# A change to a kernel

A Trainium2 kernel in Tile for eight cores. Each change is traced through the code before it is run; then its result is given, and at the end why.

## The inputs

From the reference program:

~~~python
D_MODEL = 1024
BATCH = 1
SEQ = 256
DEPTH = 2
HEAD_DIM = 64
N_ATTN_HEADS = D_MODEL // HEAD_DIM
N_DIFF_HEADS = N_ATTN_HEADS // 4
DIL_GROUPS = ((128, 1), (512, 4), (2048, 16))
HEADS_PER_DIL = (N_ATTN_HEADS - N_DIFF_HEADS) // len(DIL_GROUPS)
N_DIL_HEADS = HEADS_PER_DIL * len(DIL_GROUPS)
DIL_WIDTH = N_DIL_HEADS * HEAD_DIM
DIFF_QK_DIM = HEAD_DIM // 2
DIFF_QK_WIDTH = N_DIFF_HEADS * 2 * DIFF_QK_DIM
DIFF_V_WIDTH = N_DIFF_HEADS * HEAD_DIM
ATTN_IN_WIDTH = 3 * DIL_WIDTH + 2 * DIFF_QK_WIDTH + DIFF_V_WIDTH
ATTN_SPLITS = [DIL_WIDTH, 2 * DIL_WIDTH, 3 * DIL_WIDTH,
               3 * DIL_WIDTH + DIFF_QK_WIDTH, 3 * DIL_WIDTH + 2 * DIFF_QK_WIDTH]
BLOCK = 128
HGRN_HEADS = 8
HGRN_EXPAND = 128
HGRN_FORGET_DIM = HGRN_HEADS * HGRN_EXPAND
HGRN_VDIM = D_MODEL // HGRN_HEADS
HGRN_CHUNK = 64
HGRN_IN_WIDTH = 2 * HGRN_FORGET_DIM + 2 * D_MODEL
D_FF = 2816
N_EXPERTS = 8
TOP_K = 2
D_FF_EXPERT = 3584
N_EVEN = (DEPTH + 1) // 2
N_ODD = DEPTH // 2
def setup_float32(seed: int = 0) -> dict:
    key = jax.random.key(0)
    ks = iter(jax.random.split(key, 40))
    nrm = lambda shape, scale: jax.random.normal(next(ks), shape, F32) * scale
    gain = lambda shape: 1.0 + nrm(shape, 0.02)
    D, E, O = D_MODEL, N_EVEN, N_ODD
    return {
        "x": nrm((BATCH, SEQ, D), 1.0),
        "attn_norm": gain((E, D)),
        "attn_w_in": nrm((E, D, ATTN_IN_WIDTH), D ** -0.5),
        "dil_q_gain": gain((E, HEAD_DIM)),
        "dil_k_gain": gain((E, HEAD_DIM)),
        "diff_q_gain": gain((E, DIFF_QK_DIM)),
        "diff_k_gain": gain((E, DIFF_QK_DIM)),
        "diff_lambda_q1": nrm((E, DIFF_QK_DIM), 0.1),
        "diff_lambda_k1": nrm((E, DIFF_QK_DIM), 0.1),
        "diff_lambda_q2": nrm((E, DIFF_QK_DIM), 0.1),
        "diff_lambda_k2": nrm((E, DIFF_QK_DIM), 0.1),
        "diff_out_gain": gain((E, HEAD_DIM)),
        "attn_w_out": nrm((E, D, D), D ** -0.5),
        "ffn_norm": gain((E, D)),
        "ffn_w_gate": nrm((E, D, D_FF), D ** -0.5),
        "ffn_w_up": nrm((E, D, D_FF), D ** -0.5),
        "ffn_w_down": nrm((E, D_FF, D), D_FF ** -0.5),
        "hgrn_norm": gain((O, D)),
        "hgrn_w_in": nrm((O, D, HGRN_IN_WIDTH), D ** -0.5),
        "hgrn_lb_logits": nrm((DEPTH, HGRN_FORGET_DIM), 0.5),
        "hgrn_out_gain": gain((O, HGRN_VDIM)),
        "hgrn_w_out": nrm((O, D, D), D ** -0.5),
        "moe_norm": gain((O, D)),
        "moe_w_router": nrm((O, D, N_EXPERTS), D ** -0.5),
        "moe_w_gate": nrm((O, N_EXPERTS, D, D_FF_EXPERT), D ** -0.5),
        "moe_w_up": nrm((O, N_EXPERTS, D, D_FF_EXPERT), D ** -0.5),
        "moe_w_down": nrm((O, N_EXPERTS, D_FF_EXPERT, D), D_FF_EXPERT ** -0.5),
    }
def setup_float32(seed=0):
    import zlib
    import numpy as np
    out = dict(_drawn_inputs(seed))
    spreads = {}
    factors = {'dil_q_gain': 3.86,
     'dil_k_gain': 2.762,
     'diff_q_gain': 3.966,
     'diff_k_gain': 3.127,
     'diff_lambda_q1': 2.787,
     'diff_lambda_k1': 8.0,
     'diff_out_gain': 2.781,
     'hgrn_out_gain': 2.766,
     'ffn_norm': 3.067,
     'moe_norm': 3.418}
    for name, (base, spread) in spreads.items():
        noise = np.random.default_rng([zlib.crc32(name.encode()), seed]).standard_normal(out[name].shape)
        drawn = base * np.exp(spread * noise) if base else spread * noise
        out[name] = __import__('jax').numpy.asarray(drawn.astype(out[name].dtype))
    for name, factor in factors.items():
        out[name] = (out[name] * factor).astype(out[name].dtype)
    return out
def setup_inputs():
    return {k: jnp.asarray(v).astype(jnp.bfloat16) for k, v in setup_float32(0).items()}
~~~

## The kernel

This version passes the check below. Parts that the changes do not touch are left out, as marked.

~~~python
import contextlib
import math
import numpy as np
import ml_dtypes
import concourse.bass as bass
from concourse import mybir
from concourse.kernels.custom_comms.mesh import tile_mesh_allgather_device, tile_mesh_alltoall_device
F32 = mybir.dt.float32
F16 = mybir.dt.float16
BF = mybir.dt.bfloat16
I32 = mybir.dt.int32
U16 = mybir.dt.uint16
AF = mybir.ActivationFunctionType
ALU = mybir.AluOpType
AX = mybir.AxisListType
ALL = ("core_a", "core_b", "hbm")
RG = [list(range(8))]
# ... lines 18 to 35 left out
def const_tables():
# ... lines 37 to 44 left out
    for half in range(2):
        tq = half * 128 + np.arange(128)
        tk = (half * 128 + np.arange(256)) % 256
# ... lines 48 to 53 left out
    par = np.zeros((8, 128, 16), np.float32)
# ... lines 55 to 69 left out
class Bump:
    def __init__(self, base, size):
        self.o, self.end = base, base + size
    def __call__(self, nbytes):
        o = self.o
        self.o += (nbytes + 31) // 32 * 32
        assert self.o <= self.end, (self.o, self.end)
        return o
SZ = {F32: 4, F16: 2, BF: 2, I32: 4}
def kernel(tc, ins, outs):
# ... lines 80 to 82 left out
    ctab_d = nc.inline_tensor(cvals, name="ctabd")
# ... lines 84 to 88 left out
    bP = Bump(0, P_SZ)
# ... lines 90 to 93 left out
    with tc.sbuf_pool(name="sb", bufs=1) as pool, nc.allow_low_precision("fp16 activations"), nc.allow_non_contiguous_dma("weights"), contextlib.ExitStack() as es, tc.manual_schedule(engines={mybir.EngineType.PE, mybir.EngineType.Activation, mybir.EngineType.DVE, mybir.EngineType.SP}):
        def T(b, name, shape, dt):
            n = SZ[dt]
            for s in shape[1:]:
                n *= s
            return pool.tile(shape, dt, name=name, offset=b(n))
        idt = T(bP, "idt", [128, 128], BF)
        ctab = T(bP, "ctab", [128, 512], BF)
        id16 = T(bP, "id16", [128, 128], F16)
        blk = T(bP, "blk", [128, 134], F16)
        par = T(bP, "par", [128, 16], F32)
        an = T(bP, "an", [128, 8], BF)
# ... lines 106 to 109 left out
        col = T(bP, "col", [128, 6], F32)
        gcol = T(bP, "gcol", [128, 2], F32)
        docol = T(bP, "docol", [128, 1], F32)
        ancol = T(bP, "ancol", [128, 8], F32)
        onesb = T(bP, "onesb", [128, 128], BF)
        ones32 = T(bP, "ones32", [128, 128], F32)
# ... lines 116 to 122 stand in the diff
        idw = T(bP, "idw", [128, 136], F32)
        wrb = T(bP, "wrb", [128, 8], BF)
        idb = idt[:]
        triU = ctab[:, 0:128]
        cmask = ctab[:, 384:512]
        bE1 = Bump(E10, E1_SZ)
        wqkv = T(bE1, "wqkv", [128, 8, 12, 64], BF)
        wo = T(bE1, "wo", [128, 4, 2, 128], BF)
        bE2 = Bump(E20, E2_SZ)
        wfg = T(bE2, "wfg", [128, 8, 352], BF)
        wfu = T(bE2, "wfu", [128, 8, 352], BF)
        wfd = T(bE2, "wfd", [128, 3, 1024], BF)
        bX = Bump(X0, X_SZ)
        whi = T(bX, "whi", [128, 8, 4, 128], BF)
        who = T(bX, "who", [128, 8, 128], BF)
        v, s, g = nc.vector, nc.scalar, nc.gpsimd
        bA = Bump(GU0 + GU_SZ - 49152, 49152)
        xt = [T(bA, f"xt{i}", [128, 1024], BF) for i in range(2)]
# ... lines 141 to 153 stand in the diff
            nc.sync.dma_start(
# ... lines 155 to 161 stand in the diff
        for t, nd, nf in ((gqb, "dil_q_gain", "diff_q_gain"), (gkb, "dil_k_gain", "diff_k_gain")):
            for p0 in (0, 64):
                colload(t, 0, ins[nd], p0, 64)
            for p0 in (64, 96):
                colload(t, 1, ins[nf], p0, 32)
        gpid = g.partition_id()
        g.dma_start(out=dist[:], in_=dist_d[bass.ds((gpid % 2) * 128, 128), :])
        g.dma_start(out=par[:], in_=par_d[bass.ds(gpid * 128, 128), :])
        for i, nme in enumerate(("diff_lambda_q1", "diff_lambda_k1", "diff_lambda_q2", "diff_lambda_k2")):
            g.dma_start(out=lamb[:, i, :], in_=ins[nme][0, :].partition_broadcast(128))
        colload(dob, 0, ins["diff_out_gain"], 64, 64)
        g.dma_start(out=xo[:], in_=x2.rearrange("(i p) d -> p i d", p=128)[:, :, bass.ds(gpid * 128, 128)])
        for c, nme in enumerate(("ffn_norm", "hgrn_norm", "moe_norm", "hgrn_out_gain")):
            colload(colb, c, ins[nme], 0, 128)
        g.dma_start(out=colb[:, 4:6], in_=ins["hgrn_lb_logits"].rearrange("a d -> d a"))
        g.dma_start(out=wrb[:], in_=ins["moe_w_router"][0])
        g.dma_start(out=ctab[:], in_=ctab_d[:, 128:640])
# ... lines 179 to 184 left out
        wout = ins["attn_w_out"][0]
        for f in range(2):
            for g2 in range(2):
                b = f * 2 + g2
                q0 = g2 * 64
# ... lines 190 to 220 left out
        wz = T(bP, "wz", [128, 256], BF)
        v.memset(wz[:], 0.0)
# ... lines 223 to 225 left out
        v.memset(ones32[:], 1.0)
        id32 = idw[:, 0:128]
        epsc = T(bP, "epsc", [128, 1], F32)
        v.memset(epsc[:], EPS)
        psW = es.enter_context(tc.psum_pool(name="psW", bufs=1, reuse_waits="tile"))
        wps = psW.tile([128, 256], F32, name="wps")
        def warm(n):
            for _ in range(n):
                nc.tensor.matmul(wps[:], lhsT=wz[:, 0:128], rhs=wz[:], start=True, stop=True)
        def table(func):
            s.activation(tdum[0:1, 1:2], tdum[0:1, 0:1], func)
        table(AF.Sqrt)
        warm(20)
        with tc.psum_pool(name="psA", bufs=1, reuse_waits="tile") as ps:
            gs = T(bA, "gs", [128, 3, 8], F32)
            ghl = T(bA, "ghl", [128, 2, 8], F32)
# ... lines 242 to 271 stand in the diff
            v.tensor_copy(ebt[:, 0:1], ebt[:, 1:2])
            rsx = T(bA, "rsx", [128, 2], F32)
            s.activation(rsx[:], ssx[:], AF.Sqrt, scale=1.0 / 1024, bias=epsc[:])
            v.reciprocal(rsx[:], rsx[:])
            pq = [ps.tile([128, 128], F32, name=f"pq{f}", tag=("b2", "b6")[f]) for f in range(2)]
            pk = [ps.tile([128, 256], F32, name=f"pk{f}", tag=("b3", "b0")[f]) for f in range(2)]
            pv = ps.tile([128, 2, 256], F32, name="pv", tag="b4")
# ... lines 279 to 285 left out
            v.tensor_copy(id16[:], idb)
# ... lines 287 to 289 left out
            gk32 = T(bA, "gk32", [128, 2], F32)
            v.tensor_copy(gcol[:], gqb[:])
            v.tensor_copy(gk32[:], gkb[:])
            v.scalar_tensor_tensor(gcol[:, 0:1], gcol[:, 0:1], 0.125, gk32[:, 0:1], ALU.mult, ALU.mult)
            v.scalar_tensor_tensor(gcol[0:64, 1:2], gcol[0:64, 1:2], 0.125, gk32[0:64, 1:2], ALU.mult, ALU.mult)
# ... lines 295 to 300 stand in the diff
            for f in range(2):
                s.activation(sqq[:, f, :], pq[f][:], AF.Square, scale=0.125)
            for f in range(2):
                s.activation(sqk[:, f, :], pk[f][:], AF.Square, scale=0.125)
            kn = T(bA, "kn", [128, 2, 256], F32)
            qn = T(bA, "qn", [128, 2, 128], F32)
            s.activation(kn[:, 1, :], pk[1][:], AF.Copy)
            s.activation(qn[:, 1, :], pq[1][:], AF.Copy, scale=gcol[:, 1:2])
            vlist = [(t, z, k) for t in range(2) for z in range(2) for k in range(8)]
            def vproj(n):
                for t, z, k in vlist[:n]:
                    nc.tensor.matmul(pv[:, t, :], lhsT=(hi, lo)[z][:, k, t * 128:(t + 1) * 128], rhs=wqkv[:, k, 8:12, :], start=k + z == 0, stop=k + z == 8)
# ... lines 313 to 319 left out
            rn = T(bA, "rn", [128, 3, 5], F32)
            v.tensor_tensor(rn[:], psn[:, :, 0:5], ebt[:].unsqueeze(2).to_broadcast([128, 3, 5]), ALU.add)
            s.activation(rn[:], rn[:], AF.Sqrt)
            v.reciprocal(rn[:], rn[:])
            vproj(10)
            ex = T(bA, "ex", [128, 3, 2, 128], F32)
            v.tensor_copy(ex[:, :, 0, :].rearrange("p u (a b) -> p u a b", a=2), rn[:, :, 0:2].unsqueeze(3).to_broadcast([128, 3, 2, 64]))
            g.tensor_copy(ex[:, :, 1, 0:64], rn[:, :, 2:3].to_broadcast([128, 3, 64]))
            v.tensor_copy(ex[:, :, 1, 64:128].rearrange("p u (a b) -> p u a b", a=2), rn[:, :, 3:5].unsqueeze(3).to_broadcast([128, 3, 2, 32]))
            s.activation(qn[:, 0, :], pq[0][:], AF.Copy, scale=gcol[:, 0:1])
            s.activation(kn[:, 0, :], pk[0][:], AF.Copy)
            table(AF.Exp)
            lam = T(bA, "lam", [128, 2], F32)
            lamj = T(bA, "lamj", [128, 32], F32)
            for i in range(2):
                v.tensor_tensor_reduce(lamj[:], lamb[:, 2 * i, :], lamb[:, 2 * i + 1, :], 1.0, 0.0, ALU.mult, ALU.add, lam[:, i:i + 1])
            s.activation(lam[:], lam[:], AF.Exp)
            vs = T(bA, "vs", [128, 2, 256], F32)
            pE = [ps.tile([128, 3, 128], F32, name=f"pE{f}", tag=("b1", "b5")[f]) for f in range(2)]
            for f in (1, 0):
                for u in range(3):
                    nc.tensor.matmul(pE[f][:, u, :], lhsT=ex[:, u, f, :], rhs=id32, start=True, stop=True)
            qT = T(bA, "qT", [128, 2, 128], F32)
            kT = T(bA, "kT", [128, 2, 256], F32)
# ... lines 344 to 347 left out
            sB = ps.tile([128, 256], F32, name="sB", tag="b6")
            sD = [ps.tile([128, 256], F32, name=f"sD{i}", tag=f"b{2 + i}") for i in range(2)]
            nc.tensor.matmul(sD[0][:], lhsT=qT[64:96, 1, :], rhs=kT[64:96, 1, :], start=True, stop=True)
            nc.tensor.matmul(sD[1][:], lhsT=qT[96:128, 1, :], rhs=kT[96:128, 1, :], start=True, stop=True, tile_position=(96, 0))
# ... lines 352 to 380 stand in the diff
            v.reciprocal(Z[:, 1:3], Z[:, 1:3])
            v.tensor_tensor(Z[:, 2:3], Z[:, 2:3], nlam[:], ALU.mult)
            Pd = T(bA, "Pd", [128, 256], F32)
            v.tensor_scalar(Pd[:], Pm[:, 768:1024], Z[:, 1:2], None, ALU.mult)
            v.scalar_tensor_tensor(Pd[:], Pm[:, 1024:1280], Z[:, 2:3], Pd[:], ALU.mult, ALU.add)
            dg = T(bA, "dg", [128, 128], F32)
# ... lines 387 to 402 stand in the diff
                    nc.tensor.matmul(pp4[b][:, t, :], lhsT=Pm[:, o:o + 128], rhs=dg[:], start=True, stop=True)
            warm(4)
            for t in range(2):
                nc.tensor.matmul(pp4[3][:, t, :], lhsT=Pd[:, t * 128:(t + 1) * 128], rhs=id32, start=True, stop=True)
            v.tensor_copy(PT[:, 6:8, :], pp4[3][:])
            ptm(0)
            s.activation(PT[:, 0:2, :], pp4[0][:], AF.Copy)
            ptm(1)
            v.tensor_copy(PT[:, 2:4, :], pp4[1][:])
            pvm(3)
            s.activation(sqd[64:128, :], pm[1][64:128, :], AF.Square, scale=0.125)
            ptm(2)
            s.activation(PT[:, 4:6, :], pp4[2][:], AF.Copy)
            pvm(0)
            nc.tensor.matmul(pd[64:128, :], lhsT=blk[64:128, 70:134], rhs=sqd[64:128, :], start=True, stop=True)
            pvm(1)
            s.activation(rd[64:128, :], pd[64:128, :], AF.Sqrt, bias=epsc[64:128, :])
            v.reciprocal(rd[64:128, :], rd[64:128, :])
# ... lines 421 to 440 stand in the diff
            v.tensor_reduce(rtok[:], ss_in[:].rearrange("p r t -> p t r"), AX.X, ALU.add)
            s.activation(rtok[:], rtok[:], AF.Sqrt, bias=epsc[:], scale=1.0 / 1024)
            v.reciprocal(rtok[:], rtok[:])
        def bcast_mm(ps_tile, col_, scr):
# ... lines 445 to 451 stand in the diff
        mm = T(bP, "mm", [128, 96], F32)
        cnti = T(bP, "cnti", [1, 1], I32)
        sst_ = contextlib.ExitStack()
        psS = sst_.enter_context(tc.psum_pool(name="psS", bufs=1, reuse_waits="tile"))
        if True:
            with tc.psum_pool(name="psO", bufs=1, reuse_waits="tile") as ps:
                po = ps.tile([128, 256], F32, name="po")
                mixv = hallA[:].rearrange("p r (f t) -> p r f t", f=2)
                warm(10)
# ... lines 461 to 477 stand in the diff
                pgt = []
                for i, (f0, fn) in enumerate(FT):
                    pg = [ps.tile([128, 256], F32, name=f"pg{i}{j}", tag=f"g{2 * (i % 2) + j}") for j in range(2)]
                    for j, w in enumerate((wfg, wfu)):
                        for k in range(8):
                            nc.tensor.matmul(pg[j][0:fn, :], lhsT=w[:, k, f0:f0 + fn], rhs=hallB[:, k, :], start=k == 0, stop=k == 7)
                        if i == 0 and j == 0:
                            bcast_mm(prs, rtok, rex)
                            s.activation(rstd[:], prs[:], AF.Copy)
                    t = gu[i % 2]
                    v.tensor_tensor(t[0][0:fn, :], pg[0][0:fn, :], rstd[0:fn, :], ALU.mult)
                    s.activation(sil[i % 2][0:fn, :], t[0][0:fn, :], AF.Silu)
                    v.tensor_tensor(t[1][0:fn, :], pg[1][0:fn, :], rstd[0:fn, :], ALU.mult)
                    v.tensor_tensor(hid[0:fn, i, :], sil[i % 2][0:fn, :], t[1][0:fn, :], ALU.mult)
                snd = T(bE2, "snd", [128, 8, 256], F16)
                warm(6)
                pd2 = [ps.tile([128, 2, 256], F32, name=f"pd2{i}", tag=f"g{i}") for i in (2, 3, 0, 1)]
                for i, (f0, fn) in enumerate(FT):
# ... lines 496 to 506 stand in the diff
                tile_mesh_alltoall_device(tc, hallA[:], snd[:], replica_groups=RG)
                for b in (4, 5):
                    load_dn(b)
                pr2 = ps.tile([128, 256], F32, name="pr2", tag="g0")
# ... lines 511 to 518 stand in the diff
                lb, olb, nolb = lbv[:, 1:2], lbv[:, 2:3], lbv[:, 3:4]
                d0 = T(bH, "d0", [128, 8, 32], F32)
                d1 = T(bH, "d1", [128, 8, 32], F32)
                PTm = T(bH, "PTm", [128, 2, 64], F16)
# ... lines 523 to 529 stand in the diff
                pp = {}
                for a in (1, 0, 2, 3):
                    if a == 2:
                        pvh = ps.tile([128, 2, 128], F32, name="pvh", tag="t1")
                        for t in range(2):
                            for k in range(8):
                                nc.tensor.matmul(pvh[:, t, :], lhsT=hallB[:, k, t * 128:(t + 1) * 128], rhs=whi[:, k, 2, :], start=k == 0, stop=k == 7)
                    else:
                        pp[a] = ps.tile([128, 256], F32, name=f"pp{a}", tag=f"pp{a}")
                        for k in range(8):
                            nc.tensor.matmul(pp[a][:], lhsT=whi[:, k, a, :], rhs=hallB[:, k, :], start=k == 0, stop=k == 7)
                    if a == 1:
                        bcast_mm(prs, rtok, rex)
                        s.activation(rstd[:], prs[:], AF.Copy)
                        s.activation(lb, lbv[:, 0:1], AF.Sigmoid)
                        v.tensor_scalar(olb, lb, -1.0, 1.0, ALU.mult, ALU.add)
                        v.tensor_scalar(nolb, lb, -1.0, None, ALU.add)
                warm(8)
                nrm = {a: T(bH, f"nrm{a}", [128, 256], F32) for a in (1, 0, 3)}
                sig = {a: T(bH, f"sig{a}", [128, 256], F32) for a in (1, 0, 3)}
                kk = T(bH, "kk", [128, 256], F32)
                qs = T(bH, "qs", [128, 256], F32)
                vh = T(bH, "vh", [128, 2, 128], F16)
                G = T(bH, "G", [128, 4, 2, 32], F32)
                R = T(bH, "R", [128, 4, 2, 32], F32)
                v.tensor_tensor(nrm[1][:], pp[1][:], rstd[:], ALU.mult)
                s.activation(sig[1][:], nrm[1][:], AF.Sigmoid)
                v.tensor_scalar(d0[:].rearrange("p a b -> p (a b)"), sig[1][:], olb, lb, ALU.mult, ALU.add)
                s.activation(kk[:], sig[1][:], AF.Identity, scale=nolb, bias=olb)
# ... lines 559 to 573 left out
                QE = T(bH, "QE", [128, 4, 2, 32], F16)
# ... lines 575 to 579 left out
                v.tensor_tensor(KT[:], k4, R[:], ALU.mult)
                v.tensor_tensor(dec[:], G[:, :, 0, 31], G[:, :, 1, 31], ALU.mult)
                v.tensor_tensor(KS[:, :, 0, :], KT[:, :, 0, :], dec[:].unsqueeze(2).to_broadcast([128, 4, 32]), ALU.mult)
                v.tensor_tensor(KS[:, :, 1, :], KT[:, :, 1, :], bc(G, 1), ALU.mult)
                v.tensor_tensor(KT[:, :, 0, :], KT[:, :, 0, :], bc(G, 0), ALU.mult)
                v.tensor_tensor(QT[:, :, 0, :], QT[:, :, 0, :], bc(R, 0), ALU.mult)
                psc2 = ps.tile([128, 2, 64], F32, name="psc2", tag="t2")
                KTf = KT[:].rearrange("p a b c -> p a (b c)")
                QTf = QT[:].rearrange("p a b c -> p a (b c)")
                QEf = QE[:].rearrange("p a b c -> p a (b c)")
                pks = ps.tile([128, 2, 128], F16, name="pks", tag="t3")
# ... lines 591 to 594 left out
                kst = T(bH, "kst", [128, 2, 128], F16)
                s.activation(kst[:], pks[:], AF.Copy)
                v.copy_predicated(PTm[:], cmask.rearrange("p (a b) -> p a b", a=2).bitcast(U16), psc2[:])
                v.tensor_tensor(nrm[3][:], pp[3][:], rstd[:], ALU.mult)
                s.activation(sig[3][:], nrm[3][:], AF.Sigmoid)
                S16 = T(bH, "S16", [128, 3, 128], F16)
                S32 = T(bH, "S32", [128, 2, 128], F32)
# ... lines 602 to 604 left out
                for c in (0, 1, 2):
                    r0 = (c % 2) * 64
                    nc.tensor.matmul(kvt[c], lhsT=kst[r0:r0 + 64, c // 2, :], rhs=vh[r0:r0 + 64, c // 2, :], start=True, stop=True)
                v.tensor_copy(S32[:, 0, :], kvt[0])
                s.activation(S16[:, 0, :], kvt[0], AF.Copy)
                v.scalar_tensor_tensor(S16[:, 1, :], S32[:, 0, :], dec[:, 1:2], kvt[1], ALU.mult, ALU.add)
# ... lines 611 to 632 stand in the diff
                    nc.tensor.matmul(pso[:, t:t + 1], lhsT=so[:, t * 128:(t + 1) * 128], rhs=ones32[:, 0:1], start=True, stop=True)
# ... lines 634 to 640 stand in the diff
                os_ = T(bP, "os", [128, 256], F16)
                v.tensor_tensor(os_[:], sg[:], prb[:], ALU.mult)
                tile_mesh_allgather_device(tc, hallA[:], os_[:], "R p f -> S p R f", replica_groups=RG)
# ... lines 644 to 705 stand in the diff
                v.tensor_tensor(rt, own, M8[:, :, 1], ALU.is_ge)
                rtb = T(bP, "rtb", [128, 2], BF)
                v.tensor_copy(rtb[:], rt)
                ppos = ps.tile([128, 4], F32, name="ppos", tag="tr")
                nc.tensor.matmul(ppos[:, 0:1], lhsT=triU, rhs=rtb[:, 0:1], start=True, stop=True)
                nc.tensor.matmul(ppos[:, 1:2], lhsT=onesb[:], rhs=rtb[:, 0:1], start=True, stop=False)
# ... lines 712 to 732 stand in the diff
                        s.activation(xe[k2][:], pxe[:], AF.Copy)
                v.tensor_tensor(mm[:, 80:82], M8[:, :, 0], M8[:, :, 1], ALU.add)
                v.scalar_tensor_tensor(mm[:, 82:84], own, 2.0, mm[:, 80:82], ALU.mult, ALU.subtract)
                v.tensor_tensor(mm[:, 82:84], mm[:, 82:84], rtok[:], ALU.mult)
                s.activation(gate, mm[:, 82:84], AF.Tanh, scale=0.5)
                v.tensor_scalar(gate, gate, 0.5, 0.5, ALU.mult, ALU.add)
                v.tensor_tensor(gate, gate, rt, ALU.mult)
                for t in range(2):
                    v.tensor_scalar(selg[:, t, :], ctab[:, 128:384], pos[:, t:t + 1], gate[:, t:t + 1], ALU.is_equal, ALU.mult)
        if True:
            NB = 4
            silm = [T(bP, f"silm{i}", [128, 256], BF) for i in range(2)]
            for f in range(28):
                pg = pgs[f % NB]
                b, fo = f // 4, (f % 4) * 128
                for j in range(2):
                    for k in range(8):
                        nc.tensor.matmul(pg[:, j, :].shape_from_register(sr), lhsT=wgu[b][j][:, k, fo:fo + 128], rhs=xe[k // 2][:, k % 2, :].shape_from_register(sr), start=k == 0, stop=k == 7)
                s.activation(silm[f % 2][:], pg[:, 0, :], AF.Silu)
# ... lines 752 to 754 left out
            pst = ps.tile([128, 2, 256], BF, name="pst", tag="tr")
            for t in range(2):
                for st in range(2):
                    nc.tensor.transpose(pst[:, st, t * 128:(t + 1) * 128], selg[:, t, st * 128:(st + 1) * 128], idb)
            v.tensor_copy(sg2[:], pst[:])
            sndm = [T(Bump(X0 + 14336 + 2048 * i, 2048), f"sndm{i}", [128, 8, 2, 64], F16) for i in range(2)]
            bY = Bump(sel_off, 2048)
# ... lines 762 to 806 left out
~~~

## The check

Each version is built for the chip and then run in the instruction-level simulator with its race detector on. The run must end, and the outputs must be finite and agree with the reference within bounds. A version can fail by a data race, a semaphore race, a deadlock, NaN or inf, wrong values, a read of memory that it has not written, or a refusal by the build. The simulator fills memory that was never written with NaN and refuses most reads of bytes that still belong to an earlier tile. Tile gives a tile its slot at its first write; tiles of one tag take their slots in the order in which the code first writes them, while other ready work may be reordered; a deadlock over slots is found when the kernel is built. The race detector takes semaphore waits and drains, with what follows from them, as order. Queue order serves between TensorE's matmuls and transposes, except in the row-tile case below; on another engine it does not order a compute instruction's write after an earlier compute instruction's read, whatever the distance. It also counts as data races, when nothing orders them, two engines on one PSUM bank and 32-partition quadrant, reads included; two matmuls from different row tiles of one tiling mode into one bank and quadrant; and two Pool instructions in which different Q7 cores both read or both write the same 16 partitions, the cores being counted from each operand's start partition. A wait on an engine's compute instruction covers its earlier compute instructions. Most reads of SBUF or PSUM bytes last written under another tensor's name are refused, padding included.

## Change 1, to the kernel above

~~~diff
--- before.py
+++ after.py
@@ -116,7 +116,7 @@
         hallA = T(bP, "hallA", [128, 8, 256], F16)
         hallB = T(bP, "hallB", [128, 8, 256], F16)
         ssA = [T(bP, f"ssA{i}", [128, 8, 2], F32) for i in range(2)]
-        L9 = T(bP, "L9", [128, 8, 18], F32)
+        L9 = T(bP, "L9", [128, 8, 16], F32)
         hown = [T(bP, f"hown{i}", [128, 256], F32) for i in range(3)]
         hgs = T(bP, "hgs", [128, 256], F16)
         sst = T(bP, "sst", [128, 2], F32)
@@ -141,13 +141,15 @@
         xo = T(bA, "xo", [128, 2, 128], BF)
         dist = T(bA, "dist", [128, 1024], BF)
         lamb = T(bA, "lamb", [128, 4, 32], BF)
-        nc.sync.dma_start(out=idt[:], in_=ctab_d[:, 0:128])
+        x2 = ins["x"][0]
+        for i in range(2):
+            nc.sync.dma_start(out=xt[i][:], in_=x2[i * 128:(i + 1) * 128, :])
+        nc.scalar.dma_start(out=idt[:], in_=ctab_d[:, 0:128])
+        nc.scalar.dma_start(out=an[:], in_=ins["attn_norm"].rearrange("o (k p) -> p (o k)", p=128))
         spid = nc.sync.partition_id()
-        shalf = spid % 2
         sgrp = spid // 2
-        x2 = ins["x"][0]
-        nc.sync.dma_start(out=xt[0][:], in_=x2[bass.ds(shalf * 128, 128), :])
-        nc.sync.dma_start(out=xt[1][:], in_=x2[bass.ds(128 - shalf * 128, 128), :])
+        ahalf = s.partition_id() % 2
+        vhalf = v.partition_id() % 2
         win = ins["attn_w_in"][0]
         for i, c in enumerate((0, 1, 2, 9, 3, 4, 5, 10, 6, 7, 8, 11)):
             dst = {9: 3, 10: 7, 11: 11}.get(c, c // 3 * 4 + c % 3)
@@ -155,7 +157,6 @@
                 out=wqkv[:, :, dst, :],
                 in_=win[:, c * 256:(c + 1) * 256].rearrange("(k p) (h j) -> p k h j", p=128, h=4)[:, :, bass.ds(sgrp, 1), :].rearrange("p k h j -> p k (h j)"),
             )
-        g.dma_start(out=an[:], in_=ins["attn_norm"].rearrange("o (k p) -> p (o k)", p=128))
         g.dma_start(out=blk[:], in_=blk_d[:, :])
         def colload(t, c, ap, p0, n):
             g.dma_start(out=t[p0:p0 + n, c:c + 1], in_=ap.rearrange("o d -> d o"))
@@ -242,30 +243,30 @@
             hi_off = bA.o
             hi = T(bA, "hi", [128, 8, 256], F16)
             lo = T(bA, "lo", [128, 8, 256], F16)
+            junk_off = bA.o
             junk = T(bA, "junk", [128, 1024], BF)
-            x_off = bA.o
             xsb = T(bA, "xsb", [128, 8, 256], BF)
             ssx = T(bA, "ssx", [128, 2], F32)
-            for i in range(2):
-                pt = ps.tile([128, 8, 128], BF, name=f"ptx{i}", tag=f"b{i}")
-                for k in range(8):
-                    nc.tensor.transpose(pt[:, k, :], xt[i][:, k * 128:(k + 1) * 128], idb)
-                if i == 0:
-                    s.activation(xsb[:, :, 0:128], pt[:], AF.Copy)
-            v.tensor_copy(id32, idb)
-            v.tensor_copy(xsb[:, :, 128:256], pt[:])
             blk32 = T(bA, "blk32", [128, 6], F32)
             v.tensor_copy(ancol[:], an[:])
             v.tensor_scalar(gs[:, 0, :], ancol[:], float(2 ** 21 + 1), None, ALU.mult)
             v.tensor_tensor(gs[:, 1, :], gs[:, 0, :], ancol[:], ALU.subtract)
             v.tensor_tensor(ghl[:, 0, :], gs[:, 0, :], gs[:, 1, :], ALU.subtract)
             v.tensor_tensor(ghl[:, 1, :], ancol[:], ghl[:, 0, :], ALU.subtract)
+            v.tensor_copy(id32, idb)
+            for i in range(2):
+                pt = ps.tile([128, 8, 128], BF, name=f"ptx{i}", tag=f"b{i}")
+                for k in range(8):
+                    nc.tensor.transpose(pt[:, k, :], xt[i][:, k * 128:(k + 1) * 128], idb)
+                if i == 0:
+                    s.activation(xsb[:, :, bass.ds(ahalf * 128, 128)], pt[:], AF.Copy)
+            v.tensor_copy(xsb[:, :, bass.ds(128 - vhalf * 128, 128)], pt[:])
             for k in range(8):
                 v.tensor_scalar(hi[:, k, :], xsb[:, k, :], ghl[:, 0, k:k + 1], None, ALU.mult)
             for k in range(8):
                 v.tensor_scalar(lo[:, k, :], xsb[:, k, :], ghl[:, 1, k:k + 1], None, ALU.mult)
             for i in range(2):
-                s.activation(junk[:], xt[i][:], AF.Square, accum_out=ssx[:, i:i + 1])
+                s.activation(junk[:], xt[i][:], AF.Square, accum_out=ssx[:, bass.ds((ahalf if i == 0 else 1 - ahalf), 1)])
             bias = T(bA, "bias", [128, 4, 256], F32)
             ebt = T(bA, "ebt", [128, 3], F32)
             v.tensor_scalar(ebt[:, 1:3], ssx[:], EPS / 1024, EPS * EPS, ALU.mult, ALU.add)
@@ -295,6 +296,7 @@
             v.scalar_tensor_tensor(gcol[64:128, 1:2], gcol[64:128, 1:2], 32.0 ** -0.5, gk32[64:128, 1:2], ALU.mult, ALU.mult)
             for i in (3, 0, 1, 2):
                 v.tensor_scalar(bias[:, i, :], dist[:, i * 256:(i + 1) * 256], par[:, i:i + 1], None, ALU.mult)
+            sqq_off = bA.o
             sqq = T(bA, "sqq", [128, 2, 128], F32)
             sqk = T(bA, "sqk", [128, 2, 256], F32)
             psn = ps.tile([128, 3, 8], F32, name="psn", tag="b5")
@@ -352,29 +354,29 @@
             nc.tensor.matmul(sB[:], lhsT=qT[64:128, 0, :], rhs=kT[64:128, 0, :], start=True, stop=True)
             nc.tensor.matmul(sA[:, 256:512], lhsT=qT[0:64, 1, :], rhs=kT[0:64, 1, :], start=True, stop=True)
             nc.tensor.matmul(sA[:, 0:256], lhsT=qT[0:64, 0, :], rhs=kT[0:64, 0, :], start=True, stop=True)
+            ptx = ps.tile([128, 256], BF, name="ptxo", tag="b1")
+            for i in range(2):
+                nc.tensor.transpose(ptx[:, i * 128:(i + 1) * 128], xo[:, i, :], idb)
             vproj(16)
             nlam = T(bA, "nlam", [128, 1], F32)
             v.tensor_tensor(nlam[:], lam[:, 1:2], lam[:, 0:1], ALU.subtract)
             v.tensor_scalar(nlam[:], nlam[:], -LAM_INIT, None, ALU.add)
             v.tensor_scalar(docol[64:128, :], dob[64:128, :], 1.0 - LAM_INIT, None, ALU.mult)
-            ptx = ps.tile([128, 256], BF, name="ptxo", tag="b1")
-            for i in range(2):
-                nc.tensor.transpose(ptx[:, i * 128:(i + 1) * 128], xo[:, i, :], idb)
             sc = T(bA, "sc", [128, 1280], F32)
             mx = T(bA, "mx", [128, 4], F32)
-            Pm = T(Bump(hi_off, 8192), "Pm", [128, 1280], F32)
+            Pm = T(Bump(junk_off, 6144), "Pm", [128, 1280], F32)
             Z = T(bA, "Z", [128, 3], F32)
             for i in range(2):
                 o = 768 + 256 * i
                 v.tensor_tensor_reduce(sc[:, o:o + 256], sD[i][:], bias[:, 3, :], 1.0, -3e38, ALU.add, ALU.max, mx[:, 1 + i:2 + i])
                 v.tensor_scalar(mx[:, 1 + i:2 + i], mx[:, 1 + i:2 + i], -1.0, None, ALU.mult)
                 s.activation(Pm[:, o:o + 256], sc[:, o:o + 256], AF.Exp, bias=mx[:, 1 + i:2 + i], accum_out=Z[:, 1 + i:2 + i])
-            for t in range(2):
-                s.activation(vs[:, t, :], pv[:, t, :], AF.Copy, scale=rsx[:, t:t + 1])
             v.tensor_tensor_reduce(sc[:, 512:768], sB[:], bias[:, 2, :], 1.0, -3e38, ALU.add, ALU.max, mx[:, 3:4])
             v.tensor_tensor_reduce(sc[:, 0:512], sA[:], bias[:, 0:2, :].rearrange("p a b -> p (a b)"), 1.0, -3e38, ALU.add, ALU.max, mx[:, 0:1])
             v.tensor_scalar(mx[:, 0:1], mx[:, 0:1], mx[:, 3:4], -1.0, ALU.max, ALU.mult)
             s.activation(Pm[:, 0:768], sc[:, 0:768], AF.Exp, bias=mx[:, 0:1], accum_out=Z[:, 0:1])
+            for t in range(2):
+                s.activation(vs[:, t, :], pv[:, t, :], AF.Copy, scale=rsx[:, t:t + 1])
             xT = T(bP, "xT", [128, 256], F32)
             s.activation(xT[:], ptx[:], AF.Copy)
             table(AF.Sqrt)
@@ -387,16 +389,19 @@
             v.reciprocal(Z[:, 0:1], Z[:, 0:1])
             v.tensor_scalar(dg[:], id32, Z[:, 0:1], None, ALU.mult)
             pp4 = [ps.tile([128, 2, 128], F32, name=f"ppt{b}", tag=("b5", "b1", "b6", "b2")[b]) for b in range(4)]
-            PT = T(Bump(x_off, 4096), "PT", [128, 8, 128], F32)
+            PT = T(Bump(hi_off, 4096), "PT", [128, 8, 128], F32)
             pm = [ps.tile([128, 128], F32, name=f"pm{f}", tag=("b3", "b4")[f]) for f in range(2)]
+            pm2 = [None]
             pd = ps.tile([128, 128], F32, name="pd", tag="b0")
             mixs = T(bA, "mixs", [128, 2, 128], F16)
             sqd = T(bA, "sqd", [128, 128], F16)
             rd = T(bA, "rd", [128, 128], F32)
             def pvm(b):
                 f, g2 = b // 2, b % 2
-                for t in range(2):
-                    nc.tensor.matmul(pm[f][g2 * 64:(g2 + 1) * 64, :], lhsT=vs[:, t, b * 64:(b + 1) * 64], rhs=PT[:, 2 * b + t, :], start=t == 0, stop=t == 1)
+                if b == 2:
+                    pm2[0] = ps.tile([128, 128], F32, name="pm2", tag="b2")
+                for t in range(2):
+                    nc.tensor.matmul((pm2[0] if b == 2 else pm[f])[g2 * 64:(g2 + 1) * 64, :], lhsT=vs[:, t, b * 64:(b + 1) * 64], rhs=PT[:, 2 * b + t, :], start=t == 0, stop=t == 1)
             def ptm(b):
                 for t in range(2):
                     o = (0, 512, 256)[b] + t * 128
@@ -421,20 +426,23 @@
             v.scalar_tensor_tensor(mixs[64:128, 1, :], pm[1][64:128, :], docol[64:128, :], rd[64:128, :], ALU.mult, ALU.mult)
             pvm(2)
             s.activation(mixs[:, 0, :], pm[0][:], AF.Copy)
-            v.tensor_copy(mixs[0:64, 1, :], pm[1][0:64, :])
+            v.tensor_copy(mixs[0:64, 1, :], pm2[0][0:64, :])
             v.tensor_copy(col[:], colb[:])
             v.tensor_copy(idw[:, 128:136], wrb[:])
+            xTg = T(Bump(sqq_off, 1024), "xTg", [128, 256], F32)
+            v.tensor_scalar(xTg[:], xT[:], col[:, 0:1], None, ALU.mult)
         tile_mesh_allgather_device(tc, hallA[:], mixs[:].rearrange("p f t -> p (f t)"), "R p f -> S p R f", replica_groups=RG)
-        def send_h(h, gc, hall, ss_in):
+        def send_h(pnew, hprev, hgprev, gc, h, hall, ss_in):
+            v.scalar_tensor_tensor(hgs[:], pnew[:], gc, hgprev[:], ALU.mult, ALU.add)
+            v.tensor_tensor(h[:], pnew[:], hprev[:], ALU.add)
             s.activation(hsq[:], h[:], AF.Square)
-            v.tensor_scalar(hgs[:], h[:], gc, None, ALU.mult)
             pr = psS.tile([128, 2], F32, name="pssr", tag="prs")
             for t in range(2):
                 nc.tensor.matmul(pr[:, t:t + 1], lhsT=hsq[:, t * 128:(t + 1) * 128], rhs=onesb[:, 0:1], start=True, stop=True)
             s.activation(sst[:], pr[:], AF.Copy)
             with tc.collective(replica_groups=RG, shared_outs=[hall[:], ss_in[:]], sems=2) as cc:
+                i1 = cc.remote_dma_broadcast_einops(hall[:], hgs[:], remote_sem=cc.sems[1], repeat="R p f -> S p R f")
                 i0 = cc.remote_dma_broadcast_einops(ss_in[:], sst[:], remote_sem=cc.sems[0], repeat="R p f -> S p R f")
-                i1 = cc.remote_dma_broadcast_einops(hall[:], hgs[:], remote_sem=cc.sems[1], repeat="R p f -> S p R f")
                 cc.wait_inc(cc.sems[0], i0, acquire=[ss_in[:]])
                 cc.wait_inc(cc.sems[1], i1, acquire=[hall[:]])
         def rstd_token(ss_in):
@@ -445,7 +453,12 @@
             v.tensor_copy(scr[:], col_[:].unsqueeze(2).to_broadcast([128, 2, 128]))
             for t in range(2):
                 nc.tensor.matmul(ps_tile[:, t * 128:(t + 1) * 128], lhsT=scr[:, t, :], rhs=id32, start=True, stop=True)
+        hsq_off = bP.o
         hsq = T(bP, "hsq", [128, 256], BF)
+        g2row = T(Bump(hsq_off, 512), "g2row", [128, 128], F32)
+        h1g, h1T_, hg32 = hown
+        h1Tg = h1T_[:].rearrange("p (t d) -> p t d", t=2)
+        h3t = T(bP, "h3t", [128, 2, 128], F32)
         rstd = T(bP, "rstd", [128, 256], F32)
         rtok = T(bP, "rtok", [128, 2], F32)
         rex = T(bP, "rex", [128, 2, 128], F32)
@@ -461,17 +474,18 @@
                 for n in range(8):
                     h, f = n // 2, n % 2
                     nc.tensor.matmul(po[:], lhsT=wo[:, h, f, :], rhs=mixv[:, 2 * h:2 * h + 2, f, :], start=n == 0, stop=n == 7)
-                v.tensor_tensor(hown[0][:], po[:], xT[:], ALU.add)
+                send_h(po, xT, xTg, col[:, 0:1], hown[0], hallB, ssA[0])
             for b in range(4, 7):
                 load_gu(b)
-            send_h(hown[0], col[:, 0:1], hallB, ssA[0])
             with tc.psum_pool(name="psF", bufs=1, reuse_waits="tile") as ps:
                 FT = [(0, 128), (128, 128), (256, 96)]
                 bFF = Bump(E10, 16384)
                 hid = T(bE2, "hid", [128, 3, 256], F16)
                 gu = [[T(bFF, f"gu{i}{j}", [128, 256], F32) for j in range(2)] for i in range(2)]
                 sil = [T(bFF, f"silf{i}", [128, 256], F32) for i in range(2)]
-                warm(14)
+                h0g = T(bE2, "h0g", [128, 256], F32)
+                v.tensor_scalar(h0g[:], hown[0][:], col[:, 1:2], None, ALU.mult)
+                warm(16)
                 rstd_token(ssA[0])
                 table(AF.Silu)
                 prs = psS.tile([128, 256], F32, name="prs", tag="prs")
@@ -496,11 +510,8 @@
                     for d in range(8):
                         nc.tensor.matmul(pd2[d // 2][:, d % 2, :], lhsT=wfd[0:fn, i, d * 128:(d + 1) * 128], rhs=hid[0:fn, i, :], start=i == 0 and d % 2 == 0, stop=i == 2 and d % 2 == 1)
                         if i == 2 and d % 2 == 1:
-                            if d == 7:
-                                v.tensor_copy(snd[:, 6, :], pd2[3][:, 0, :])
-                                s.activation(snd[:, 7, :], pd2[3][:, 1, :], AF.Copy)
-                            elif d == 3:
-                                s.activation(snd[:, 2:4, :], pd2[1][:], AF.Copy)
+                            if d % 4 == 3:
+                                s.activation(snd[:, d - 1:d + 1, :], pd2[d // 2][:], AF.Copy)
                             else:
                                 v.tensor_copy(snd[:, d - 1:d + 1, :], pd2[d // 2][:])
                 table(AF.Sqrt)
@@ -511,8 +522,7 @@
                 warm(16)
                 for r in range(8):
                     nc.tensor.matmul(pr2[:], lhsT=id16[:], rhs=hallA[:, r, :], start=r == 0, stop=r == 7)
-                v.tensor_tensor(hown[1][:], pr2[:], hown[0][:], ALU.add)
-            send_h(hown[1], col[:, 1:2], hallB, ssA[1])
+                send_h(pr2, hown[0], h0g, col[:, 1:2], hown[1], hallB, ssA[1])
             with tc.psum_pool(name="psH", bufs=1, reuse_waits="tile") as ps:
                 bH = Bump(E10, E1_SZ)
                 lbv = T(bP, "lbv", [128, 4], F32)
@@ -523,7 +533,17 @@
                 g.memset(d1[:], 0.0)
                 g.memset(PTm[:], 0.0)
                 v.tensor_tensor(lbv[:, 0:1], col[:, 5:6], col[:, 4:5], ALU.subtract)
-                warm(14)
+                ph1 = ps.tile([128, 2, 128], F32, name="ph1", tag="t2")
+                for t in range(2):
+                    nc.tensor.matmul(ph1[:, t, :], lhsT=hown[1][:, t * 128:(t + 1) * 128], rhs=id32, start=True, stop=True)
+                v.tensor_scalar(rex[:, 0, :], id32, col[:, 2:3], None, ALU.mult)
+                pg2 = ps.tile([128, 128], F32, name="pg2", tag="t3")
+                nc.tensor.matmul(pg2[:], lhsT=ones32[:], rhs=rex[:, 0, :], start=True, stop=True)
+                s.activation(h3t[:], ph1[:], AF.Copy)
+                v.tensor_scalar(h1g[:], hown[1][:], col[:, 2:3], None, ALU.mult)
+                v.tensor_copy(g2row[:], pg2[:])
+                v.tensor_tensor(h1Tg, h3t[:], g2row[:].unsqueeze(1).to_broadcast([128, 2, 128]), ALU.mult)
+                warm(6)
                 rstd_token(ssA[1])
                 table(AF.Sigmoid)
                 prs = psS.tile([128, 256], F32, name="prs2", tag="prs")
@@ -611,22 +631,16 @@
                 v.scalar_tensor_tensor(S32[:, 1, :], S32[:, 0, :], dec[:, 1:2], kvt[1], ALU.mult, ALU.add)
                 v.scalar_tensor_tensor(S16[:, 2, :], S32[:, 1, :], dec[:, 2:3], kvt[2], ALU.mult, ALU.add)
                 po2 = [ps.tile([128, 2, 64], F32, name=f"po{i}", tag=("pp0", "t2")[i]) for i in range(2)]
-                oo = T(bH, "oo", [128, 256], F32)
                 so = T(bH, "so", [128, 256], F32)
-                poi = ps.tile([128, 256], F32, name="poi", tag="t3")
-                def intra(c):
+                so4 = so[:].rearrange("p (a b c) -> p a b c", a=2, b=2)
+                for c in (0, 2, 1, 3):
                     r0 = (c % 2) * 64
-                    nc.tensor.matmul(po2[c % 2][:, c // 2, :], lhsT=vh[r0:r0 + 64, c // 2, :], rhs=PTm[r0:r0 + 64, c // 2, :], start=True, stop=True)
-                for c in (0, 2, 1, 3):
-                    intra(c)
+                    nc.tensor.matmul(po2[c % 2][:, c // 2, :], lhsT=vh[r0:r0 + 64, c // 2, :], rhs=PTm[r0:r0 + 64, c // 2, :], start=c < 2, stop=False)
                 for c in (1, 2, 3):
-                    nc.tensor.matmul(poi[:, c * 64:(c + 1) * 64], lhsT=S16[:, c - 1, :], rhs=QEf[:, c, :], start=True, stop=True)
+                    nc.tensor.matmul(po2[c % 2][:, c // 2, :], lhsT=S16[:, c - 1, :], rhs=QEf[:, c, :], start=False, stop=c >= 2)
                 table(AF.Sqrt)
-                oo4 = oo[:].rearrange("p (a b c) -> p a b c", a=2, b=2)
-                s.activation(oo4[:, :, 0, :], po2[0][:], AF.Copy)
-                s.activation(oo4[:, :, 1, :], po2[1][:], AF.Copy)
-                v.tensor_tensor(oo[:, 64:256], oo[:, 64:256], poi[:, 64:256], ALU.add)
-                s.activation(so[:], oo[:], AF.Square)
+                s.activation(so4[:, :, 0, :], po2[0][:], AF.Square)
+                s.activation(so4[:, :, 1, :], po2[1][:], AF.Square)
                 warm(8)
                 pso = ps.tile([128, 2], F32, name="pso", tag="t1")
                 for t in range(2):
@@ -634,7 +648,9 @@
                 ro = T(bH, "ro", [128, 2], F32)
                 s.activation(ro[:], pso[:], AF.Sqrt, bias=epsc[:], scale=1.0 / 128)
                 sg = T(bH, "sg", [128, 256], F32)
-                v.scalar_tensor_tensor(sg[:], sig[3][:], col[:, 3:4], oo[:], ALU.mult, ALU.mult)
+                sg4, sig4 = (x_[:].rearrange("p (a b c) -> p a b c", a=2, b=2) for x_ in (sg, sig[3]))
+                for i in range(2):
+                    v.scalar_tensor_tensor(sg4[:, :, i, :], sig4[:, :, i, :], col[:, 3:4], po2[i][:], ALU.mult, ALU.mult)
                 v.reciprocal(ro[:], ro[:])
                 prb = ps.tile([128, 256], F32, name="prb", tag="pp1")
                 bcast_mm(prb, ro, rex)
@@ -644,62 +660,61 @@
                 for b in (0, 1, 2, 3):
                     load_dn(b)
                 ph = ps.tile([128, 256], F32, name="ph", tag="t1")
+                phT = [ps.tile([128, 128], F32, name=f"phT{t}", tag=("t2", "t3")[t]) for t in range(2)]
+                pl = ps.tile([128, 2, 8], F32, name="pl", tag="pp0")
+                hgT = hgs[:].rearrange("p (t d) -> p t d", t=2)
+                plw = T(bP, "plw", [128, 2, 8], F32)
+                def h2T(t):
+                    for r in range(8):
+                        nc.tensor.matmul(phT[t][:], lhsT=hallA[:, r, t * 128:(t + 1) * 128], rhs=who[:, r, :], start=r == 0, stop=r == 7)
                 warm(14)
                 for r in range(8):
                     nc.tensor.matmul(ph[:], lhsT=who[:, r, :], rhs=hallA[:, r, :], start=r == 0, stop=r == 7)
-                v.tensor_tensor(hown[2][:], ph[:], hown[1][:], ALU.add)
+                v.scalar_tensor_tensor(hg32[:], ph[:], col[:, 2:3], h1g[:], ALU.mult, ALU.add)
+                h2T(0)
+                for t in range(2):
+                    nc.tensor.matmul(pl[:, t, :], lhsT=hg32[:, t * 128:(t + 1) * 128], rhs=idw[:, 128:136], start=True, stop=True)
+                h2T(1)
+                s.activation(plw[:], pl[:], AF.Copy)
+                for t in range(2):
+                    v.tensor_tensor(rex[:, t, :], phT[t][:], g2row[:], ALU.mult)
+                    v.tensor_tensor(hgT[:, t, :], rex[:, t, :], h1Tg[:, t, :], ALU.add)
+                for t in range(2):
+                    v.tensor_tensor(h3t[:, t, :], phT[t][:], h3t[:, t, :], ALU.add)
+                    s.activation(rex[:, t, :], h3t[:, t, :], AF.Square, accum_out=sst[:, t:t + 1])
             bM = Bump(X0, X_SZ)
             hidm = T(bM, "hidm", [128, 28, 256], BF)
             xe = [T(bM, f"xe{k}", [128, 2, 256], BF) for k in range(4)]
             sel_off = bM.o
-            sel = T(bM, "sel", [128, 2, 256], F16)
+            sel = T(bM, "sel", [128, 2, 256], BF)
             selg = T(bM, "selg", [128, 2, 256], BF)
             sg2 = T(bM, "sg2", [128, 2, 256], BF)
-            hg32 = hown[1]
-            h3t = T(bP, "h3t", [128, 2, 128], F32)
             hallT = hallB[:].rearrange("p (t r) d2 -> p t r d2", t=2).rearrange("p t r (q d) -> p t (r q) d", q=2)
-            hgT = hgs[:].rearrange("p (t d) -> p t d", t=2)
-            plw = T(bP, "plw", [128, 2, 9], F32)
-            sq32 = hown[0]
+            hb = hallT.bitcast(BF)
             sst_.close()
             ps = sst_.enter_context(tc.psum_pool(name="psM", bufs=1, reuse_waits="tile"))
             pgs = [ps.tile([128, 2, 256], F32, name=f"pgm{i}") for i in range(4)]
             if True:
-                v.tensor_scalar(hg32[:], hown[2][:], col[:, 2:3], None, ALU.mult)
-                s.activation(sq32[:], hown[2][:], AF.Square)
-                ptm_ = [ps.tile([128, 137], F32, name=f"ptm{t}", tag=f"r{t}") for t in range(2)]
-                for t in range(2):
-                    tk = slice(t * 128, (t + 1) * 128)
-                    nc.tensor.matmul(ptm_[t][:, 0:136], lhsT=hg32[:, tk], rhs=idw[:], start=True, stop=True)
-                for t in range(2):
-                    tk = slice(t * 128, (t + 1) * 128)
-                    nc.tensor.matmul(ptm_[t][:, 136:137], lhsT=sq32[:, tk], rhs=ones32[:, 0:1], start=True, stop=True)
-                v.tensor_copy(hgT[:, 0, :], ptm_[0][:, 0:128])
-                s.activation(hgT[:, 1, :], ptm_[1][:, 0:128], AF.Copy)
-                v.tensor_copy(plw[:, 0, :], ptm_[0][:, 128:137])
-                v.tensor_copy(plw[:, 1, :], ptm_[1][:, 128:137])
-                with tc.collective(replica_groups=RG, shared_outs=[hallT, L9[:]], sems=2) as cc:
+                with tc.collective(replica_groups=RG, shared_outs=[hallT, L9[:], ssA[0][:]], sems=3) as cc:
                     i0 = cc.remote_dma_broadcast_einops(L9[:], plw[:].rearrange("p t e -> p (t e)"), remote_sem=cc.sems[0], repeat="R p f -> S p R f")
                     i1 = cc.remote_dma_broadcast_einops(hallT, hgT, remote_sem=cc.sems[1], repeat="R p t d -> S p t R d")
+                    i2 = cc.remote_dma_broadcast_einops(ssA[0][:], sst[:], remote_sem=cc.sems[2], repeat="R p f -> S p R f")
                     cc.wait_inc(cc.sems[0], i0, acquire=[L9[:]])
+                    cc.wait_inc(cc.sems[2], i2, acquire=[ssA[0][:]])
                     cc.wait_inc(cc.sems[1], i1, acquire=[hallT])
-                ph3 = ps.tile([128, 2, 128], F32, name="ph3", tag="tr")
-                for t in range(2):
-                    nc.tensor.transpose(ph3[:, t, :], hown[2][:, t * 128:(t + 1) * 128], id32)
-                s.activation(h3t[:], ph3[:], AF.Copy)
-                for p_ in pgs:
-                    v.memset(p_[:], 0.0)
-                warm(14)
-                lg = mm[:, 0:18].rearrange("p (t e) -> p t e", t=2)
-                v.tensor_reduce(mm[:, 0:18], L9[:].rearrange("p r f -> p f r"), AX.X, ALU.add)
-                s.activation(rtok[:], lg[:, :, 8], AF.Sqrt, bias=epsc[:], scale=1.0 / 1024)
-                table(AF.Silu)
+                pxr = [ps.tile([128, 2, 256], F32, name=f"pxr{i}", tag=f"r{i}") for i in range(2)]
+                for p_ in pgs + pxr:
+                    for j in range(2):
+                        nc.tensor.matmul(p_[:, j, :], lhsT=wz[:, 0:128], rhs=wz[:], start=True, stop=True)
+                warm(4)
+                lg = mm[:, 0:16].rearrange("p (t e) -> p t e", t=2)
+                v.tensor_reduce(mm[:, 0:16], L9[:].rearrange("p r f -> p f r"), AX.X, ALU.add)
                 L = mm[:, 20:36].rearrange("p (a b) -> p a b", a=2)
                 M8 = mm[:, 36:52].rearrange("p (a b) -> p a b", a=2)
                 t16 = mm[:, 52:68].rearrange("p (a b) -> p a b", a=2)
                 own, gate, rt, rtr = mm[:, 68:70], mm[:, 70:72], mm[:, 72:74], mm[:, 74:76]
                 pos = mm[:, 76:79]
-                v.tensor_tensor(t16, lg[:, :, 0:8], par[:, 4:12].unsqueeze(1).to_broadcast([128, 2, 8]), ALU.mult)
+                v.tensor_tensor(t16, lg, par[:, 4:12].unsqueeze(1).to_broadcast([128, 2, 8]), ALU.mult)
                 v.tensor_reduce(own, t16, AX.X, ALU.add)
                 for t in range(2):
                     v.max(M8[:, t, :], lg[:, t, 0:8])
@@ -712,21 +727,23 @@
                 nc.tensor.matmul(ppos[:, 1:2], lhsT=triU, rhs=rtb[:, 1:2], start=False, stop=True)
                 nc.tensor.matmul(ppos[:, 2:3], lhsT=onesb[:], rhs=rtb[:, 0:1], start=True, stop=False)
                 nc.tensor.matmul(ppos[:, 2:3], lhsT=onesb[:], rhs=rtb[:, 1:2], start=False, stop=True)
-                v.reciprocal(rtok[:], rtok[:])
-                v.tensor_tensor(rtr, rt, rtok[:], ALU.mult)
                 v.tensor_copy(pos, ppos[:, 0:3])
                 v.tensor_scalar(cnti[:], ppos[0:1, 2:3], 1.0, 256.0, ALU.max, ALU.min)
                 for t in range(2):
-                    v.tensor_scalar(sel[:, t, :], ctab[:, 128:384], pos[:, t:t + 1], rtr[:, t:t + 1], ALU.is_equal, ALU.mult)
+                    v.tensor_scalar(sel[:, t, :], ctab[:, 128:384], pos[:, t:t + 1], rt[:, t:t + 1], ALU.is_equal, ALU.mult)
+                rstd_token(ssA[0])
+                table(AF.Silu)
+                v.tensor_scalar(hb[:, 0, :, :], hallT[:, 0, :, :], rtok[:, 0:1], None, ALU.mult)
+                s.activation(hb[:, 1, :, :], hallT[:, 1, :, :], AF.Copy, scale=rtok[:, 1:2])
                 nreg = nc.tensor.value_load(cnti[0:1, 0:1], min_val=1, max_val=256)
                 sr = nc.tensor.shape_register(0)
                 nc.tensor.move_shape([sr], [[(1, nreg)]])
                 for k2 in range(4):
-                    pxe = ps.tile([128, 2, 256], F32, name="pxe", tag=f"r{k2}") if k2 < 2 else pgs[k2]
+                    pxe = pxr[k2] if k2 < 2 else pgs[k2]
                     for j in range(2):
                         k = 2 * k2 + j
                         for t in range(2):
-                            nc.tensor.matmul(pxe[:, j, :], lhsT=hallT[:, t, k, :], rhs=sel[:, t, :], start=t == 0, stop=t == 1)
+                            nc.tensor.matmul(pxe[:, j, :].shape_from_register(sr), lhsT=hb[:, t, k, :], rhs=sel[:, t, :].shape_from_register(sr), start=t == 0, stop=t == 1)
                     if k2 % 2 == 0:
                         v.tensor_copy(xe[k2][:], pxe[:])
                     else:
~~~

### Trace

1. Hunks in order.
 - L9: 18 to 16 columns.
 - Loads: `xt` in fixed order on SP; `idt`, `an` on the Activation queue; `ahalf`, `vhalf` registers.
 - x transposes: `xsb` and `ssx` written at register offsets; `junk_off` and `sqq_off` recorded.
 - Attention: `ptx` (b1) earlier, `vs` later, `Pm` at `junk_off`, `PT` at `hi_off`, `pm2` on b2, `xTg` at `sqq_off`.
 - `send_h`: takes the PSUM sum, the broadcasts swap order. `g2row` lies over `hsq`; `h1g`, `h1T_`, `hg32` name `hown[0..2]`; `h3t` moves up.
 - FFN: `load_gu(4..6)` after `send_h`, `h0g` in E2, `snd` copies regrouped.
 - HGRN: `ph1` (t2), `pg2` (t3); `po2` accumulates both parts, `oo` and `poi` go; `phT` (t2, t3), `pl` (pp0).
 - MoE: three semaphores, zeroing by matmul, `hb` bitcast, `sel` in bf16, `pxe` with a register shape.

2. Token order. Half 0: `xt[0]` goes to columns 0..127 and `xt[1]` to 128 - 0 = 128..255. Half 1: `xt[0]` goes to 128..255 and `xt[1]` to 128 - 128 = 0..127. So the core's own tokens come first, as the old loads had them. `ssx` uses column `ahalf` then `1 - ahalf`: 0,1 or 1,0, the same order. Both halves of `xsb` are written before `hi` reads `xsb[:, k, :]`, and Tile's dependency covers the ScalarE half.

3. Is `Pm` too large or too early? `junk` is 2048 bytes and `xsb` 4096, so 6144; `Pm` needs 1280 x 4 = 5120. Readers of `xsb` are the `hi` and `lo` products, which feed the projections that the scores depend on. `Pm` columns 768..1279 and then 0..767 are all written by Exp before being read. Closed.

4. `PT` takes 8 x 128 x 4 = 4096 bytes, exactly `hi` (8 x 256 x 2). The last readers of `hi` are the `vproj` matmuls. The visible calls take 10 and 16 of 32 entries; the rest of the function and any other call are left out. `pv` must be finished for `vs`, and all printed calls come before `PT` in the code, so the overlay gets its wait.

5. PSUM in attention. Tag b2 is first written by earlier tiles, then `pp4[3]`, then `pm2` inside `pvm(2)`. `v.tensor_copy(PT[:, 6:8, :], pp4[3][:])` has come earlier, so b2 can be freed. `pm2` is written on partitions 0..63 and read there by `pm2[0][0:64, :]`. `pm[1][64:128]` comes from `pvm(3)` alone. `ptx` on b1 follows `pE[0]`, whose values the score matmuls already need; its reader `xT` precedes `pp4[1]`. The later `vs` still precedes `pm[1]` on b4. No slot cycle shows.

6. `xTg` is 1024 bytes, the size of `sqq`, in the 49152-byte tail of the gate/up area. Would a weight load overwrite it? A weight block of two [8, 512] bf16 parts is 16384 bytes, so three blocks fill that tail, and `load_gu(4..6)` now stand after `send_h(po, xT, xTg, ...)`. Tile's wait for the last use of the earlier tile on these bytes closes it; `load_gu` itself is left out.

7. `send_h` values: `hgs` = pnew x gc + hgprev. First: `xTg` = xT x col 0. Second: `h0g` = h0 x col 1. Both equal h x gain. Each VectorE operation has one PSUM input. The exchanged broadcasts keep their own semaphore (i0 with 0, i1 with 1), and each wait names its own.

8. `h0g`: does it survive to the second `send_h`, with `load_dn(4)`, `load_dn(5)` in between? E2 holds 5632 + 5632 + 6144 = 17408, then `hid` 1536, so `h0g` begins at 18944 and `snd` ends at 24064. E2_SZ and the addresses of the down blocks are left out. No printed line shows a conflict; this stays open as a risk.

9. `hown` reuse. `h1g` writes `hown[0]`, whose last reader was the second `send_h`. `ph1` and `h1g` read `hown[1]` before `h1Tg` overwrites it. `hg32` is `hown[2]`, written fully before `pl`. `h3t` holds transposed h1 and later has `phT` added, giving the transposed h2 formerly made through `ph3`. `g2row` (512 bytes) covers `hsq` (512 bytes), which no one reads after the second `send_h`. `pg2` = ones x diag(gain) puts the gain in each row. Sound.

10. `po2` bits. Bank 0: c = 0 with start clears the bank's bits and sets columns 0..63; c = 2 without start finds clear bits and overwrites 64..127; inter c = 2 adds. Bank 1: c = 1 start, c = 3 overwrites, inter c = 1 and 3 add. The Trainium skill gives this as a working idiom: first_mm only on the first matmul in the bank, with disjoint columns. Output spans all 128 partitions. Row tiles: `po2[0]` takes only rows 0..63 and then full-height matmuls, `po2[1]` only rows 64..127 and then full-height, so no bank sees two row tiles of one mode.

11. ScalarE squares `po2` and VectorE reads it for `sg`. That is a two-engine pair on one bank, reads included; Tile's bank tracker serializes same-bank accesses of two engines within a tensor. `so` and `sg` are written in both halves.

12. psH tags: pp1, pp0, pp3, t1, t2, t3 are six banks, plus `wps` and `prs`, eight in all. `ph1` then `psc2` on t2, `pg2` then `pks` on t3, each read before its successor. psM: four `pgm`, r0, r1, tr and `wps`, again eight.

13. Second half of HGRN: `phT[t]` = hallA.T x who, shape [128 tokens, 128]. `hgT` = phT x g2row + h1Tg, the gained h2. `sst` accumulates the squares of h2 over the core's 128 channels, so the sum over eight cores in `rstd_token(ssA[0])` is the full norm. `plw` is [128, 16] after flattening and L9 [128, 8, 16]: they match, as does `mm[:, 0:16]`.

14. MoE fill. `wz` is zero, so both 256-column halves of `pgs` and `pxr` become zero. `pxe` then writes only the first count columns with start, and the second t adds there. The Trainium skill says first_mm clears bits and not data, so the tail stays 0 and the full copy to `xe` reads written bytes. The same register shape is already used in the gate matmuls.

15. `hb` is the same bytes, equal element size; in place, each element lands on its source. rtok is the reciprocal by then, which the later gate line also needs. Scaling moves from `sel` to `hb`, so `xe` is unchanged up to bf16 rounding. `rt` is 0 or 1, exact in bf16. `ssA[0]`'s earlier reader was the FFN norm.

16. Forecast: no fault follows from the printed lines. The riskiest new access is `po2`'s mixed accumulation, closed by `start=c < 2`; the unseen E2 layout under `h0g` is the main remainder. A pass is expected.

Verdict before the run: it passes the check (chance of passing: 80 in 100).

### Result

The version passed the check.

## Why change 1 passed

A near version read memory that it had not written, or went out of bounds:

~~~text
concourse.bass_interp.WorkerFailure: Worker process crashed during simulation: 1 (exit code 1), 2 (exit code 1), 3 (exit code 1), 4 (exit code 1), 5 (exit code 1), 6 (exit code 1), 7 (exit code 1), 8 (exit code 1)
Worker 1 raised RuntimeError: Attempt to read data for psum tensor pxe_1412 (id: 64) accessed memory that's potentially conflicting with
- pv_441 (line 279, id: 8)
- ph_1284 (line 662, id: 55)
(The other workers' errors are in this exception's `raised`, and on stderr.)
~~~

From that version to this one:

~~~diff
--- before.py
+++ after.py
@@ -703,5 +703,6 @@
                     cc.wait_inc(cc.sems[2], i2, acquire=[ssA[0][:]])
                     cc.wait_inc(cc.sems[1], i1, acquire=[hallT])
-                for p_ in pgs:
+                pxr = [ps.tile([128, 2, 256], F32, name=f"pxr{i}", tag=f"r{i}") for i in range(2)]
+                for p_ in pgs + pxr:
                     for j in range(2):
                         nc.tensor.matmul(p_[:, j, :], lhsT=wz[:, 0:128], rhs=wz[:], start=True, stop=True)
@@ -739,5 +740,5 @@
                 nc.tensor.move_shape([sr], [[(1, nreg)]])
                 for k2 in range(4):
-                    pxe = ps.tile([128, 2, 256], F32, name="pxe", tag=f"r{k2}") if k2 < 2 else pgs[k2]
+                    pxe = pxr[k2] if k2 < 2 else pgs[k2]
                     for j in range(2):
                         k = 2 * k2 + j
~~~

The place where it could most easily have broken is the token gather in the expert layer. Its matmul now writes only a register-given count of columns, `pxe[:, j, :].shape_from_register(sr)`, while `s.activation(xe[k2][:], pxe[:], AF.Copy)` still copies whole [128, 2, 256] tiles. With a count below 256 the remaining columns must already hold bytes written under that tensor's name.

The near version zeroed only `pgs` and made a fresh `pxe` on tags r0 and r1 for `k2 < 2`. The full copy then read columns that nobody had written as `pxe`; the message names `pxe_1412` and the earlier owners `pv_441` and `ph_1284`, tensors of closed pools on the same PSUM bytes. That rule comes from the message and the check: most reads of bytes last written under another tensor's name are refused.

Here `pxr` is allocated before the loop, `for p_ in pgs + pxr:` writes both 256-column halves of all six tiles with `wz`, which is zeroed by `v.memset(wz[:], 0.0)`, and `pxe = pxr[k2] if k2 < 2 else pgs[k2]` keeps the name. The later start clears bits, not data, as the Trainium skill states, so the tail stays 0. Before change 1 the matmul wrote all 256 columns.

On a chip. No chip run of this version is shown, and a pass in the simulator leaves that open.

The trace in hindsight. Step 14 decided it: both halves of `pgs` and `pxr` are zeroed and "the full copy to `xe` reads written bytes". Its words name the zeros but not the tensor-name rule that the near version broke. 

Step 16 ranks `po2` as riskiest; the near version's failure was in step 14's place. The pass settles, for this check, the open doubt on `h0g` in step 8. Steps 4, 6 and 8 rested on left-out lines: other `vproj` calls, `load_gu`, E2_SZ and the down blocks. Step 6's block of 16384 bytes was taken from the width that `wgu[b][j][:, k, fo:fo + 128]` implies, not from a printed allocation.

To carry over. When a PSUM write is narrowed to a run-time count, check that every later full-width read finds all its columns already written under the same tile's name, for each tile the loop can pick.
